# A change to a kernel

A Trainium2 kernel in raw Bass. Each change is traced through the code before it is run; then its result is given, and at the end why.

## The inputs

From the reference program:

~~~python
D_MODEL = 1024
BATCH = 1
SEQ = 256
DEPTH = 2
GRID_W = 64
CTX_LEN = 256
N_MIXERS = 2
N_HEADS = 16
HEAD_DIM = D_MODEL // N_HEADS
NA_KH = 8
NA_KW = 16
NA_QCB = NA_KW
NA_KCB = 2 * NA_KW
WA_KV_HEADS = 4
WA_GROUPS = N_HEADS // WA_KV_HEADS
WA_WINDOW = 128
WA_BLOCK = 128
D_FF = 2816
FFN_RES = 0.5
ROPE_BASE = 10000.0
N_MOD = 9
ALPHA = (2 * DEPTH) ** 0.25
BETA = (8 * DEPTH) ** -0.25
LN_EPS = 1e-5
NEG_INF = -1e30
N_NA_LAYERS = (DEPTH + 1) // 2
N_WA_LAYERS = DEPTH // 2
SGU_HEADS = 4
SGU_HEAD_DIM = 64
SGU_W = SGU_HEADS * SGU_HEAD_DIM
CHUNK = 128
FNET_GROUPS = 4
FNET_GROUP_DIM = 64
FNET_W = FNET_GROUPS * FNET_GROUP_DIM
MLA_HEADS = 4
QK_NOPE_DIM = 128
QK_ROPE_DIM = 64
QK_DIM = QK_NOPE_DIM + QK_ROPE_DIM
V_DIM = 128
Q_LORA = 256
KV_LORA = 128
MLA_W = MLA_HEADS * V_DIM
Q_BLOCK = 128
ROPE_THETA = 10000.0
OFF_U = 0
OFF_V = OFF_U + SGU_W
OFF_F = OFF_V + SGU_W
OFF_Q = OFF_F + FNET_W
OFF_KV = OFF_Q + Q_LORA
OFF_KR = OFF_KV + KV_LORA
N_EXPERTS = 16
EPS = 1e-6
def setup_inputs(seed=0):
    out = dict(first_inputs(seed))
    for name, value in second_inputs(seed + 1).items():
        if name != "x":
            out[name + "_2"] = value
    return out
def setup_inputs(seed=0):
    import zlib
    import numpy as np
    out = dict(_drawn_inputs(seed))
    spreads = {}
    factors = {'ctx': 3.528,
     'b_mod': 7.356,
     'na_rpb': 8.0,
     'wa_sinks': 8.0,
     'ctx_2': 3.392,
     'b_ada_2': 4.233,
     'sgu_norm_2': 8.0,
     'b_sgu_2': 8.0,
     'q_lora_norm_2': 8.0,
     'kv_lora_norm_2': 8.0,
     'q_norm_2': 8.0,
     'k_norm_2': 8.0}
    for name, (base, spread) in spreads.items():
        noise = np.random.default_rng([zlib.crc32(name.encode()), seed]).standard_normal(out[name].shape)
        drawn = base * np.exp(spread * noise) if base else spread * noise
        out[name] = __import__('jax').numpy.asarray(drawn.astype(out[name].dtype))
    for name, factor in factors.items():
        out[name] = (out[name] * factor).astype(out[name].dtype)
    return out
~~~

## The kernel

This version passes the check below. Parts that the changes do not touch are left out, as marked.

~~~python
# ... lines 1 to 4 stand in the diff
from concourse import mybir
F32 = mybir.dt.float32
F32R = mybir.dt.float32r
ALU = mybir.AluOpType
ACT = mybir.ActivationFunctionType
AXX = mybir.AxisListType.X
ds = bass.ds
P = 128
D = 1024
KD = D // P
S = 256
C = 256
T = S + C
LAT, CTX = slice(0, S), slice(S, T)
GROUPS = (LAT, CTX)
NORM_BANKS = (4, 6)
DEPTH = 2
FF = 2816
FT = FF // P
HALVES = ((0, 12), (12, 10))
GRID_W = 64
ROWS = S // GRID_W
HEADS = 16
HD = 64
NA_KH, NA_KW = 8, 16
RPB_PAD = 48
RPB_W = 2 * NA_KW - 1 + 2 * RPB_PAD
ALPHA = float((2 * DEPTH) ** 0.25)
LN_EPS, RMS_EPS = 1e-5, 1e-6
NEG = -1e30
RING = 4
AHEAD = 3
MOD_RING = 4
MOD_COLS = 1024
FIRST_BLOCKS = 2
RIDERS = (
    ((("w_mod", 0, 2, 2, 2, 2), ("w_ada_2", 1, 3, 1, 1, 1)), (("w_mod", 0, 6, 1, 2, 4),),
     (("w_mod", 0, 4, 2, 2, 2), ("w_ada_2", 1, 4, 1, 1, 1)), (("w_mod", 0, 7, 1, 2, 4),)),
    ((("w_mod", 0, 8, 1, 2, 2), ("w_mod", 1, 0, 1, 2, 2), ("w_mod", 1, 7, 1, 1, 1)), (("w_mod", 1, 3, 1, 2, 2), ("w_mod", 1, 5, 1, 1, 2)),
     (("w_mod", 1, 1, 2, 2, 2), ("w_ada_2", 1, 2, 1, 1, 1)), (("w_mod", 1, 4, 1, 2, 4),)),
    ((("w_ada_2", 1, 0, 2, 2, 2), ("w_mod", 1, 8, 1, 1, 1)), (("w_ada_2", 0, 3, 1, 2, 2), ("w_mod", 1, 6, 1, 1, 2)),
     (("w_ada_2", 0, 0, 2, 2, 2), ("w_ada_2", 1, 5, 1, 1, 1)), (("w_ada_2", 0, 4, 1, 2, 4),)),
# ... lines 47 to 53 left out
RING_SLOTS = tuple(tuple(2 * r + e for r in ring for e in range(2)) for ring in ((5, 6, 0, 1, 2, 3, 4), (7, 5, 6, 0, 1, 2, 3, 4)))
EXPERT_UNIT = 2048
# ... lines 56 to 62 left out
    at, out = 0, {}
# ... lines 64 to 74 left out
        at, w = lay[name]
# ... lines 76 to 125 left out
for _i, _tile in enumerate(VEC_TILES):
# ... lines 127 to 130 left out
class Counts:
    def __init__(self, sems, start=()):
        self.sems, self.n, self.var, self.last = sems, dict(start), {}, None
    def sem(self, key):
        return self.sems[key.split(":")[0]]
    def value(self, key, more=0):
        return self.n.get(key, 0) + self.var.get(key, 0) + more
    def next(self, key, k=1):
        self.n[key] = self.n.get(key, 0) + k
        return self.sem(key), self.value(key)
    def peek(self, key, more=0):
        return self.sem(key), self.value(key, more)
    def filled(self, b):
        return self.sems[f"bank_ready{b}"], self.value(f"bank_read{b}")
# ... lines 145 to 153 left out
        before = dict(self.n)
# ... lines 155 to 167 left out
SEMS = (
# ... lines 169 to 183 left out
    + [f"expert_full{r}" for r in range(len(RING_SLOTS[1]))]
# ... lines 185 to 190 left out
def ffn_loops(riders):
    yield "up", 0, 0, 1, 1, None
    for half, (_, nf) in enumerate(HALVES):
        for kind, first, last, ridden in (("up", 1 - half, nf // 2, riders[2 * half]), ("down", 0, KD // 2, riders[2 * half + 1])):
# ... lines 195 to 200 left out
N_LOADS = DEPTH + 4 + 2 + 1 + 1 + 6 + 4
def build(nc, a, out):
# ... lines 203 to 205 left out
    def at(name, shape, dt, offset):
        return nc.alloc_sbuf_tensor_at(name, shape, dt, offset=offset)
# ... lines 208 to 213 left out
    ring_at = top[0]
# ... lines 215 to 220 left out
    big = top[0]
# ... lines 222 to 230 left out
    eps_ln, eps_rms, eps_eps = small[:, 61:62], small[:, 62:63], small[:, 63:64]
    sinks, nsinks = small[:, 8:24], small[:, 24:40]
    KB = 1024
    hsum = tmp[:, 3, :]
    vrow = at("vrow", [P, 4, P], F32, big)
    xtok = at("xtok", [P, 4, D], F32, big + 2 * KB)
    hhi = at("hhi", [P, 12, T], F32R, big)
    hlo = at("hlo", [P, 12, T], F32R, big + 24 * KB)
    hm = at("hm", [P, KD, T], F32, big + 48 * KB)
    mrow = at("mrow", [P, MOD_COLS // 4], F32, big + 48 * KB)
    acc = at("acc", [P, 2, MOD_COLS], F32, big + 52 * KB)
    first_row = at("first_row", [P, MOD_COLS // 4], F32, big + 34 * KB)
    ctx_in = at("ctx_in", [P, KD, T], F32, xin_at + 16 * KB)
    aohi = at("aohi", [P, KD, T], F32R, big)
    aolo = at("aolo", [P, KD, T], F32R, big + 16 * KB)
    qW = at("qW", [P, 4, S], F32, big + 32 * KB)
    kW = at("kW", [P, 2, T], F32, big + 36 * KB)
    vF = at("vF", [P, T], F32, big + 40 * KB)
    vW = at("vW", [P, 2, 4, P], F32, big + 42 * KB)
    masked = at("masked", [P, 2, T + 8], F32, big + 46 * KB)
    pTW = at("pTW", [P, 2, 4, S], F32, big + 56 * KB)
    qN = at("qN", [P, 2, T], F32, big + 32 * KB)
    kN = at("kN", [P, 2, T], F32, big + 36 * KB)
    vN = at("vN", [P, 2, 4, P], F32, big + 40 * KB)
    vT = at("vT", [P, T], F32, big + 44 * KB)
    probN = [at("probN0", [P, 2, T], F32, big + 46 * KB), tmp[:, 0:2, :]]
    pTN = [at(f"pTN{g}", [P, 2, 4 - 2 * g, S], F32, big + o * KB) for g, o in enumerate((50, 58))]
    gate_row = tables[:, lay["dft_n"][0]:lay["dft_n"][0] + D]
    outT = at("outT", [P, 2, D], F32, big)
    px = at("px", [P, 9, T], F32, big)
    vtok = at("vtok", [P, 4, 2 * P], F32, big + 8 * KB)
    fd = at("fd", [P, 4, 4 * P], F32, big + 12 * KB)
    wsT = tmp[:, 2, :].rearrange("p (h c) -> p h c", c=P)
    kr_raw = tmp[:, 3, :]
    gated = at("gated", [P, 2, 2, P], F32, big + 18 * KB)
    qn = at("qn", [P, 4, T], F32, big + 20 * KB)
    qr = at("qr", [P, 2, T], F32, big + 28 * KB)
    kn = at("kn", [P, 4, T], F32, big + 32 * KB)
    kr = at("kr", [P, 2, T], F32, big + 40 * KB)
    vt = at("vt", [P, 4, T], F32, big + 44 * KB)
    sq = at("sq", [P, 6, T], F32, big + 52 * KB)
# ... lines 272 to 279 stand in the diff
    ohw = tmp
    small_at = top[0]
    mod_ring = at("mod_ring", [P, MOD_RING, MOD_COLS], F32, small_at)
    first_mod = [at(f"first_mod{i}", [P, KD // 2, MOD_COLS], F32, o) for i, o in enumerate(
        (xin_at, xin_at + 16 * KB, small_at, big + 18 * KB))]
    assert small_at + 16 * KB <= nc.sbuf_usable_end
    probW = [at(f"probW{i}", [P, 2, T + 8], F32, o) for i, o in enumerate((big + 51 * KB, small_at))]
    bt = [at(f"bt{i}", [P, 2, 2, T], F32, small_at + 8 * KB * i) for i in range(2)]
    assert small_at + 16 * KB <= nc.sbuf_usable_end
    wuq = new("wuq", [P, 2, 768])
    wukv = new("wukv", [P, D])
    wsgu = new("wsgu", [P, 4, P])
    bsgu = new("bsgu", [P, 2, P])
    wr = new("wr", [P, KD, N_EXP])
    st = at("st", [P, N_EXP // 2, S], F32, small_at)
    aff = new("aff", [P, 4, 2 * N_EXP])
    top8 = new("top8", [P, 8])
    wr_scaled = new("wr_scaled", [P, 2, KD, 2 * N_EXP])
    spread_cols = new("spread_cols", [P, KD, 4, KD])
    gains = new("gains", [P, 4, KD])
    shifted = new("shifted", [P, 2, N_EXP])
    tok_stat = new("tok_stat", [P, 4, 4])
    oh = at("oh", [P, 4, N_EXP, CAP], F32R, small_at)
    ysb = at("ysb", [P, D], F32, small_at + 8 * KB)
    hid = wr_scaled.rearrange("p g k e -> p (g k e)")
    hid_at = tables_at + 4 * lay["wa_mask"][0]
    hidT = at("hidT", [P, 4, P], F32, hid_at)
    sg = at("sg", [P, D_EXP], F32, hid_at + 2 * KB)
    def tab(name, *cols):
        at0, w = lay[name]
        return tables[:, at0:at0 + w] if not cols else tables[:, at0 + cols[0]:at0 + cols[1]]
    def v(name, i=0, n=None):
        tile, row, cnt = VEC[name]
        return vec[:, tile, row + i:row + i + (cnt - i if n is None else n)]
    MOD_IN = (0, 1, 0, 2)
    def mcol(m, j, k, g):
        return mod[:, MOD_IN[m], j * KD + k, g:g + 1]
    SHIFT1, SCALE1, GATE1, SHIFT2, SCALE2, GATE2, SHIFT3, SCALE3, GATE3 = range(9)
    with ExitStack() as ctx:
        s = {name: ctx.enter_context(nc.semaphore(name)) for name in SEMS}
        bank = [ctx.enter_context(nc.psum_tensor(f"bank{b}", [P, T], F32)) for b in range(8)]
# ... lines 321 to 326 left out
        def coming_products(n):
            if n < 3:
                return range(8 * n, 8 * n + 8)
            at0 = 24 + 6 * (n - 3)
            return range(at0, min(at0 + 6, 24 * (KD - 1)))
        def tiles_done(n):
            return [i // KD % 3 for i in coming_products(n) if i % KD == KD - 1]
        def mirrored(x):
            v = x.rearrange("p (r c) -> p r c", c=GRID_W)
            steps = [list(d) for d in v.ap]
            steps[2][0] = -steps[2][0]
            return bass.AP(v.tensor, v.offset + GRID_W - 1, steps)
        WA_STEPS = 16
        WA_COMING = {-1: ("q", 2, 0, KD), 0: ("q", 3, 0, KD), 1: ("k", 1, 0, KD // 2), 2: ("k", 1, KD // 2, KD), 3: ("q", 4, 0, KD),
                     4: ("q", 5, 0, KD), 6: ("v", 1, 0, KD // 2), 7: ("v", 1, KD // 2, KD), 8: ("q", 6, 0, KD), 9: ("q", 7, 0, KD)}
        WA_TURNS = {0: (0, "q", 2), 2: (1, "q", 3), 3: (1, "k", 1), 4: (0, "q", 4), 5: (0, "q", 5), 8: (0, "v", 1), 9: (0, "q", 6), 10: (1, "q", 7)}
        ROPED = [("k", 0), ("q", 0), ("q", 1)] + [x[1:] for _, x in sorted(WA_TURNS.items()) if x[1] != "v"]
        NA_BEGUN = {27: [(0, k) for k in range(5)], 28: [(0, 5)] + [(1, k) for k in range(3)], 29: [(1, k) for k in range(3, 6)] + [(0, 6)],
                    30: [(1, 6)] + [(2, k) for k in range(3)], 31: [(2, k) for k in range(3, 7)]}
        WA_BEGUN = {10: [(0, k) for k in (0, 2, 1, 3)], 11: [(1, k) for k in (0, 2, 1, 3)], 12: [(2, k) for k in (0, 2, 1, 3)],
                    13: [(0, 4), (0, 6)], 14: [(1, 4), (1, 6)], 15: [(2, 4), (2, 6)]}
        MLA_BEGUN = ({3: [(0, 2), (0, 3)], 4: [(1, 2), (1, 3)], 5: [(0, 0), (0, 1)], 6: [(1, 0), (1, 1), (0, 4)], 7: [(0, 5), (1, 4), (1, 5)]},
                     {1: [(0, 2), (0, 3)], 2: [(1, 2), (1, 3), (0, 0), (0, 1)], 3: [(1, 0), (1, 1), (0, 4), (0, 5), (1, 4), (1, 5)]})
        MLA_SPLIT = ((3, 5), (1, 2))
        WA_LOADS = [1, 1, 1, 2, 2] + [2 if WA_COMING[n_][0] == "q" else 1 for n_ in sorted(WA_COMING) if WA_COMING[n_][3] == KD]
        def two_heads(j):
            first = j // 4 * 8 + j % 4
            return first, first + 5 - 2 * (j % 2)
        def outputs(x, j):
            tile = j // 4 * 4 + j % 4 // 2
            return x[:, tile:tile + 3:2, LAT]
        def roped(kind, j):
            return kW[:, j, LAT] if kind == "k" else qW[:, j % 4, :]
        IN_ORDER = (8, 6, 7, 9, 4, 5, 2, 3, 0, 1)
        def mla_steps(ctx_too):
            for pair in range(MLA_HEADS // 2):
                for g in range(2 if ctx_too else 1):
                    for tt in range(2):
                        yield pair, g, tt, 4 - 2 * g, tt == 1 and g == int(ctx_too)
        def gather_bank(g, k, groups):
            return 4 + k % 2 + 2 * g if groups == 2 else 4 + k % 4
# ... lines 368 to 387 stand in the diff
            if kind == "up":
                return [(s["up_used"], done)]
            lat = 2 * (l * PAIRS + p) + part + 1
            return [(s[f"down_used{i}"], lat), (s[f"down_used{2 + i}"], lat)]
        @block.sync
        def _(sp):
            n = Counts(s)
            unit_no = [0]
            def unit(src, width):
                slot = unit_no[0] % RING
                unit_no[0] += 1
                sp.wait_ge(*n.next("split_ready"))
                kt, cols = src.shape[1], src.shape[2]
                dst = raw[:, slot, 0:kt * cols].rearrange("p (k c) -> p k c", k=kt)
                sp.dma_start(dst, src).then_inc(s[f"raw_full{slot}"], 16)
            def up_down(w_in, w_out, riders, after_three=None):
                wi = w_in.rearrange("(k p) n -> p k n", p=P)
                wo = w_out.rearrange("(k p) n -> p k n", p=P)
                for kind, half, start, times, reps, rider in ffn_loops(riders):
                    f0, nf = HALVES[half]
                    with n.loop(sp, times, dict(split_ready=4 * reps)) as i:
                        for u in range(4 * reps):
                            rep, q = u // 4, u % 4
                            if after_three and q == 3:
                                after_three()
                                after_three = None
                            if kind == "up":
                                f, part = q // 2, q % 2
                                unit(wi[:, :, ds(i * (256 * reps) + ((f0 + 2 * (start + rep) + f) * P + part * FF), P)], 1024)
                            else:
                                d, part = q // 2, q % 2
                                k0 = f0 + part * (nf // 2)
                                unit(wo[:, k0:k0 + nf // 2, ds(i * (256 * reps) + (2 * (start + rep) + d) * P, P)], nf // 2 * P)
            def columns(w, tiles):
                view = w.rearrange("(k p) n -> p k n", p=P)
                with n.loop(sp, tiles // 4, dict(split_ready=4)) as i:
                    for j in range(4):
                        unit(view[:, :, ds(i * 512 + j * P, P)], 1024)
            sp.wait_ge(*n.next("zeroed"))
            for name in ("c", "c_ctx", "c_2", "c_ctx_2"):
                tile, row, cnt = VEC[name]
                src = a[name] if name in ("c_ctx", "c_ctx_2") else a[name][0]
                sp.dma_start(vrow[row:row + cnt, tile, :], src.rearrange("(r c) -> r c", c=P)).then_inc(s["inputs_loaded"], 16)
            sp.dma_start(tables[:, 0:P], a["tables"][:, 0:P]).then_inc(s["inputs_loaded"], 16)
            first = a["w_mod"][0].rearrange("(h k p) n -> h p k n", k=KD // 2, p=P)
            def first_block(i):
                for half in range(2):
                    sp.dma_start(first_mod[2 * i + half][:, :, :], first[half][:, :, i * MOD_COLS:(i + 1) * MOD_COLS])\
                        .then_inc(s[f"mod_first{2 * i + half}"], 16)
            first_block(0)
            for g, name in enumerate(("x", "ctx")):
                sp.dma_start(xtok[:, 2 * g:2 * g + 2, :],
                             a[name][0].rearrange("(t p) d -> p t d", p=P)).then_inc(s["tokens_loaded"], 16)
            def scale_and_tables():
                at0 = lay["fold"][0]
                sp.dma_start(tables[:, at0:], a["tables"][:, at0:]).then_inc(s["fold_loaded"], 16)
                first_block(1)
                sp.dma_start(tables[:, P:at0], a["tables"][:, P:at0]).then_inc(s["tables_loaded"], 16)
            for l in range(DEPTH):
                if l == 0:
                    up_down(a["ffn_w_in"][0, 0], a["ffn_w_out"][0, 0], RIDERS[0], scale_and_tables)
                else:
                    up_down(a["ffn_w_in"][1, 0], a["ffn_w_out"][1, 0], RIDERS[2])
                if l == 0:
                    w = a["na_w_qkv"][0].rearrange("(k p) n -> p k n", p=P)
                    with n.loop(sp, 2, dict(split_ready=12)) as i:
                        for j in range(4):
                            for part in range(3):
                                unit(w[:, :, ds(i * 512 + (j * P + part * D), P)], 1024)
                    columns(a["na_w_o"][0], KD)
                else:
                    w = a["wa_w_qkv"][0].rearrange("(k p) n -> p k n", p=P)
                    def two_queries(j):
                        slot = unit_no[0] % RING
                        unit_no[0] += 1
                        sp.wait_ge(*n.next("split_ready"))
                        dst = raw[:, slot, :].rearrange("p (k c) -> p k c", k=KD)
                        for e, head in enumerate(two_heads(j)):
                            sp.dma_start(dst[:, :, e * HD:(e + 1) * HD], w[:, :, head * HD:(head + 1) * HD]).then_inc(s[f"raw_full{slot}"], 16)
                    def keys_or_values(first):
                        unit(w[:, :, D + first * P:D + (first + 1) * P], 1024)
                    keys_or_values(0)
                    keys_or_values(2)
                    two_queries(0)
                    two_queries(1)
                    for step_no in sorted(WA_COMING):
                        kind, j, first, _ = WA_COMING[step_no]
                        if kind == "q":
                            two_queries(j)
                        elif first == 0:
                            keys_or_values(j + 2 * (kind == "v"))
                    columns(a["wa_w_o"][0], KD)
                up_down(a["ffn_w_in"][l, 1], a["ffn_w_out"][l, 1], RIDERS[2 * l + 1])
            for l in range(DEPTH):
                w = a["w_in_2"][l].rearrange("(k p) n -> p k n", p=P)
                for j in IN_ORDER:
                    unit(a["w_kr"][l].rearrange("(k p) n -> p k n", p=P) if j == 9 else w[:, :, j * P:(j + 1) * P], 1024)
# ... lines 485 to 495 stand in the diff
                        sp.wait_ge(s["split_ready"], RING + issued)
                    elif slot == 2:
                        sp.wait_ge(s["units_done"], RING + issued)
                    if kind == "down":
# ... lines 500 to 506 stand in the diff
                            sp.wait_ge(sem, value)
            for half in range(2):
                for t, key in enumerate(("out_ready", "out_copied")):
                    sp.wait_ge(*n.next(key))
                    part = slice(half * 512, (half + 1) * 512)
                    sp.dma_start(out[0, t * P:(t + 1) * P, part], outT[:, t, part]).then_inc(s["stored"], 16)
            sp.wait_ge(*n.next("stored", 4 * 16))
        @block.tensor
        def _(pe):
            n = Counts(s, {"split_ready:use": RING, "macs_done": MACS_AHEAD})
            use_no = [0]
            pe.sem_inc(s["units_done"], RING)
            pe.sem_inc(s["row_summed"], 4)
            for b in range(8):
                pe.sem_inc(s[f"bank_read{b}"], 1)
            def acquire(b):
                pe.wait_ge(*n.next(f"bank_read{b}:free"))
            def evacuated(b):
                pe.wait_ge(*n.peek(f"bank_read{b}:free", 1))
            def passed():
                pe.sem_inc(s["pe_passed"], 1)
            def unit():
                slot = use_no[0] % RING
                use_no[0] += 1
                pe.wait_ge(*n.next("split_ready:use"))
                return slot
            def warm(b, times, width=S):
                evacuated(b)
                for _ in range(times):
                    pe.matmul(bank[b][:, 0:width], tab("ident"), tables[:, 0:width], start=True, stop=True, skip_group_check=True)
            def mod_step(b, k, weights, name="w_mod"):
                cond = conds[:, int(name == "w_ada_2")]
                four = weights.rearrange("p (j q c) -> p q j c", j=2, q=4)
                for q in range(4):
                    pe.matmul(bank[b][32 * q:32 * q + 32, 0:MOD_COLS // 4], cond[:, k, :], four[:, q],
                              start=(k == 0), stop=(k == KD - 1), skip_group_check=True).then_inc(s[f"mod_used{q}"], 1)
            def turn_row(b, row, read=None):
                for j in range(2):
                    mm = pe.matmul(bank[b][:, 8 * j:8 * j + 8], row[:, j * P:(j + 1) * P], tab("fold"), start=True, stop=True,
                                   skip_group_check=True)
                    if j == 0 and read is not None:
                        mm.then_inc(s[f"bank_ready{read}"], 1)
                mm.then_inc(s[f"bank_ready{b}"], 1)
            def first_mods():
                for i in range(FIRST_BLOCKS):
                    acquire(i)
                    for k in range(KD):
                        part = 2 * i + k // (KD // 2)
                        if k % (KD // 2) == 0:
                            pe.wait_ge(*n.next(f"mod_first{part}", 16))
                        mod_step(i, k, first_mod[part][:, k % (KD // 2), :])
# ... lines 558 to 563 left out
            def product(b, slot, kt, k0, hi, lo, cols, first, last, x_wait=False, done="units_done", w0=0):
                for k in range(kt):
                    if x_wait:
                        pe.wait_ge(*n.next("x_ready"))
                    wh, wl = (w[:, slot, (w0 + k) * P:(w0 + k + 1) * P] for w in (whi, wlo))
# ... lines 569 to 595 left out
            def first_products(banks, all_cols, before, spare, width=S):
# ... lines 597 to 601 left out
                for k in range(KD):
                    pe.wait_ge(s["x_ready"], before + k + 1)
                    for b, slot in zip(banks, slots):
                        cols = all_cols[b] if isinstance(all_cols, tuple) else all_cols
                        wh, wl = (w[:, slot, k * P:(k + 1) * P] for w in (whi, wlo))
# ... lines 607 to 616 left out
            def mean_of(g):
# ... lines 618 to 621 left out
                for j, x in enumerate(summed):
# ... lines 623 to 643 left out
            def stop_by_halves(tiles, lat_banks, ctx_banks, hi, lo, turn=None):
                slots = []
                for parts, b in zip(tiles, lat_banks):
                    acquire(b)
                    for j, (k0, kt) in enumerate(parts):
# ... lines 649 to 653 left out
                for i, (parts, b) in enumerate(zip(tiles, ctx_banks)):
                    acquire(b)
                    for j, (k0, kt) in enumerate(parts):
                        slot, last = slots[i * len(parts) + j], j == len(parts) - 1
                        if i + j == 0:
                            product(b, slot, 3, k0, hi, lo, CTX, True, False, done=None)
                            mean_of(0)
                            product(b, slot, kt - 3, k0 + 3, hi, lo, CTX, False, last, w0=3)
                        else:
                            product(b, slot, kt, k0, hi, lo, CTX, j == 0, last)
# ... lines 664 to 667 left out
            def products_by_halves(banks, lat_only=None):
                before = input_tiles(2)
                slots = []
                def tile(b, slot, g, k, last, done):
                    wh, wl = (w[:, slot, k * P:(k + 1) * P] for w in (whi, wlo))
# ... lines 673 to 682 left out
                for g in range(2):
                    for k in range(KD):
                        pe.wait_ge(s["x_ready"], before + g * KD + k + 1)
                        for j, b in enumerate(banks[:2]):
# ... lines 687 to 696 left out
            def up_down(cols, riders, new_cond=False, new_context=False, by_halves=False):
                before = None if by_halves else input_tiles()
                for kind, half, start, times, reps, rider in ffn_loops(riders):
# ... lines 700 to 702 left out
                    if new_context and (kind, half, start) == ("down", 0, 0):
# ... lines 704 to 710 left out
                    if kind == "down" and start == 0:
# ... lines 712 to 714 left out
                    used = [0, 1, 2, 3] if kind == "up" else [0, 1]
                    loop = {"split_ready:use": 4 * reps, **{f"bank_read{b}:free": reps for b in used}, **{f"bank_read{b}:free": 1 for b in [6, 7] * m},
                            **{f"mod_full{r}": 16 * m * KD // MOD_RING for r in range(MOD_RING)}, "macs_done": rider[3] * KD if on_dve else 0}
                    with n.loop(pe, times, loop):
                        if kind == "up" and half == 0 and start == 0:
# ... lines 720 to 727 left out
                            continue
                        divided = cols.stop == T and (kind, half) == ("down", 1)
                        for u in range(4 * reps):
# ... lines 731 to 743 left out
                            if kind == "up":
                                acquire(q)
                                product(q, unit(), KD, 0, xhi, xlo, cols, True, True)
                            else:
                                b, part = q // 2, q % 2
                                if part == 0:
# ... lines 750 to 752 left out
                                product(b, unit(), nf // 2, part * (nf // 2), hhi, hlo, cols, part == 0, part == 1)
# ... lines 754 to 875 left out
            def window():
# ... lines 877 to 879 left out
                def scores(n_):
                    j, tt = n_ // 2, n_ % 2
                    if tt == 0:
                        pe.wait_ge(s["q_ready"], rope0 + ROPED.index(("q", j)) + 1)
# ... lines 884 to 897 left out
                def coming(n_):
                    kind, t, k0, k1 = WA_COMING[n_]
                    b = "kvq".index(kind)
# ... lines 901 to 986 left out
            for l in range(DEPTH):
                ctx_too = l < DEPTH - 1
# ... lines 989 to 1006 left out
            def small_product(b, pairs, o=slice(0, T), rows=slice(0, P), acq=True, ready=True):
                if acq:
                    acquire(b)
                for j, (lhs, rhs) in enumerate(pairs):
# ... lines 1011 to 1013 left out
            for l in range(DEPTH):
                ctx_too = l < DEPTH - 1
# ... lines 1016 to 1088 left out
                for j, x in enumerate((qr[:, 0, LAT], qr[:, 1, LAT], kr[:, 0, LAT], kr[:, 1, LAT])):
# ... lines 1090 to 1114 left out
                def fourier(i):
                    acquire(i)
                    for g in range(len(tts) // 2):
                        for part in range(2):
                            for t in range(2):
                                mm = pe.matmul(bank[i][:, g * S:(g + 1) * S], fd[:, 2 * g + t, i * S + part * P:i * S + (part + 1) * P],
                                               tab("dft_n", (2 * part + t) * S, (2 * part + t + 1) * S),
                                               start=(part + t == 0), stop=(part + t == 2), skip_group_check=True)
                    mm.then_inc(s["mixed"], 1)
                def gate(half):
# ... lines 1125 to 1174 left out
                gate(0)
                for n_, (pair, g, tt, nk, last) in enumerate(steps):
# ... lines 1177 to 1188 left out
                    if n_ == 0 and ctx_too:
                        gate(1)
# ... lines 1191 to 1275 left out
                def gate_up(p, i, steps=range(KD)):
                    if steps.start == 0:
                        acquire(i)
                    for j in steps:
                        if j % 4 == 0:
                            names = [(kind, i, j // 4) for kind in ("gate", "up")]
                            slots = [expert_slot(l, p, name)[1] for name in names]
                            for name in names:
                                pe.wait_ge(*expert_full(l, p, name))
                        for g in range(groups if p + i == 0 else 0):
                            pe.wait_ge(*placed[g, j])
                        for part, done in enumerate(("gate_used", "up_used")):
                            mm = pe.matmul(bank[i][part * HD:part * HD + ns, :], gathered[l][:, j, 2 * p + i, 0:ns],
                                           experts[slots[part]][:, j % 4 * 512:(j % 4 + 1) * 512],
# ... lines 1290 to 1298 left out
                def down(p):
# ... lines 1300 to 1302 left out
                    for j in range(4):
                        if j % 2 == 0:
                            names = [("down", i, j // 2) for i in range(2)]
                            slots = [expert_slot(l, p, name)[1] for name in names]
                            for name in names:
                                pe.wait_ge(*expert_full(l, p, name))
                        for half in range(groups):
                            for t in range(4):
                                i = t % 2
                                g, part = (t // 2, half) if ctx_too else (0, t // 2)
                                mm = pe.matmul(bank[2 + part][t * CAP:(t + 1) * CAP, :], hidT[:, j, i * HD + g * CAP:i * HD + (g + 1) * CAP],
                                               experts[slots[i]][:, j % 2 * D + part * 512:j % 2 * D + (part + 1) * 512],
# ... lines 1315 to 1323 left out
                def add_outputs(p, rounds):
                    for r in rounds:
# ... lines 1326 to 1328 left out
                        mm = pe.matmul(bank[4 + r][:, :], st[0:HD, p, t * P:(t + 1) * P], ysb[0:HD, half * 512:(half + 1) * 512],
                                       start=False, stop=(p == PAIRS - 1), skip_group_check=True)
                        if p == PAIRS - 1:
# ... lines 1332 to 1365 left out
                for p in range(PAIRS):
# ... lines 1367 to 1384 left out
                    down(p)
                combine(PAIRS - 1, range(4))
        @block.scalar
        def _(act):
# ... lines 1389 to 1391 left out
            loads = deque()
# ... lines 1393 to 1397 left out
            def split():
# ... lines 1399 to 1401 left out
                slot = split_no[0] % RING
                split_no[0] += 1
                act.wait_ge(*n.next(f"raw_full{slot}", 16 * (loads.popleft() if loads else 1)))
                act.wait_ge(*n.next("units_done:free"))
                act.activation(whi[:, slot, :], raw[:, slot, :], ACT.Copy).then_inc(*n.mark("hi_ready"))
# ... lines 1407 to 1413 left out
            def condition(name):
                tile, row, cnt = VEC[name]
                src = vec[:, tile, row:row + 2 * KD].rearrange("p (g k) -> p k g", g=2)
                own()
                act.activation(conds[:, int(name != "c"), :, 0:2], src, ACT.Silu).then_inc(*n.mark("cond_ready"))
# ... lines 1419 to 1436 left out
            def input_of(src, scale, bias, cols, split_too=True):
                groups = [(g, c) for g, c in enumerate(GROUPS) if c.start < cols.stop]
                written = []
                for k in range(KD + 1):
                    if k < KD:
                        act.wait_ge(*n.next("scaled"))
                        for g, c in groups:
                            x = 1.0 if scale is None else scale(k, g)
                            act.activation(hm[:, k, c], src[:, k, c], ACT.Identity, bias=bias(k, g), scale=x)\
# ... lines 1446 to 1450 left out
            def halves_modulated(m, scale):
                for g, c in enumerate(GROUPS):
# ... lines 1453 to 1485 left out
            def up_down(cols, riders, next_loads=()):
                for kind, half, start, times, reps, rider in ffn_loops(riders):
                    m = rider is not None
                    on_dve = m and rider[3] > 0
                    used = [0, 1, 2, 3] if kind == "up" else [0, 1]
                    last = next_loads and (kind, half) == ("down", 1)
                    assert not last or times == 1
                    for runs in (times,):
                        with n.loop(act, runs, strides(reps, **{f"bank_read{b}": reps for b in used}, **{f"bank_read{b}": 1 for b in [6, 7] * m},
                                                       **{f"mod_used{q}": KD * (m and not on_dve) for q in range(4)}, row_summed=4 * on_dve)):
                            for step_no in range(2 * reps):
# ... lines 1497 to 1499 left out
                                if cols.stop == T and (kind, half) == ("down", 1) and step_no == 2 * reps - 2:
# ... lines 1501 to 1511 left out
                                if kind == "up":
# ... lines 1513 to 1531 left out
            def neighbourhood():
# ... lines 1533 to 1552 left out
                for n_ in range(STEPS):
                    pair, g, tt, nk = step(n_)
                    for e in range(2):
                        act.wait_ge(*n.filled(5 + e))
                        src = bank[5 + e][:, 0:nk * P].rearrange("p (k q) -> p k q", q=P)
                        act.activation(pTN[g][:, e, :, tt * P:(tt + 1) * P], src, ACT.Copy).then_inc(*n.mark(f"bank_read{5 + e}"))
# ... lines 1559 to 1576 left out
            def window():
# ... lines 1578 to 1605 left out
                for n_ in range(WA_STEPS):
# ... lines 1607 to 1609 left out
                    for e in range(2):
                        act.wait_ge(*n.filled(5 + e))
                        src = bank[5 + e][:, :].rearrange("p (k q) -> p k q", q=P)
                        act.activation(pTW[:, e, :, tt * P:(tt + 1) * P], src, ACT.Copy).then_inc(*n.mark(f"bank_read{5 + e}"))
# ... lines 1614 to 1618 left out
                    if ends:
                        kind, t, _, _ = WA_COMING[n_]
                        act.wait_ge(*n.next("units_done"))
                        move(kind, t, "kvq".index(kind))
# ... lines 1623 to 1629 left out
            def out_projection(by_halves):
                if by_halves:
                    for i, b in enumerate((0, 1, 2, 3, 0, 1)):
# ... lines 1633 to 1647 left out
            for l in range(DEPTH):
# ... lines 1649 to 1651 left out
            for name, src in (("b_ada", a["b_ada_2"].rearrange("l (r c) -> (l r) c", c=P)), ("sgu", a["sgu_norm_2"].rearrange("l (r c) -> (l r) c", c=P)),
# ... lines 1653 to 1655 left out
                act.dma_start(vrow[row:row + cnt, tile, :], src).then_inc(s["inputs_loaded"], 16)
            for name, src in (("qr", a["q_norm_2"][:, P:QK_DIM]), ("kr", a["k_norm_2"][:, P:QK_DIM])):
                tile, row, cnt = VEC[name]
                for e in range(2):
                    act.dma_start(vrow[row:row + cnt, tile, e * HD:(e + 1) * HD], src).then_inc(s["inputs_loaded"], 16)
# ... lines 1661 to 1674 left out
            for l in range(DEPTH):
                ctx_too = l < DEPTH - 1
# ... lines 1677 to 1709 left out
            def copy(b, dst, src):
                act.wait_ge(*n.filled(b))
                act.activation(dst, src, ACT.Copy).then_inc(*n.mark(f"bank_read{b}"))
            n.next("h_ready", 7)
            for l in range(DEPTH):
                ctx_too = l < DEPTH - 1
# ... lines 1716 to 1796 left out
                for n_, (pair, g, tt, nk, last) in enumerate(steps):
                    for e in range(2):
                        act.wait_ge(*n.filled(5 + e))
                        src = bank[5 + e][:, 0:nk * P].rearrange("p (k q) -> p k q", q=P)
                        act.activation(pT2[:, e, 0:nk, tt * P:(tt + 1) * P], src, ACT.Copy).then_inc(*n.mark(f"bank_read{5 + e}"))
# ... lines 1802 to 1827 left out
                for i in range(2 * nt):
                    tt, half, b = i // 2, i % 2, 5 + i % 3
                    act.wait_ge(*n.filled(b))
                    src = bank[b][:, :].rearrange("p (a j) -> p j a", j=KD)
                    dst = (slice(0, P), slice(0, KD), tt, slice(half * HD, (half + 1) * HD))
                    act.activation(token_parts[l][2][dst], src, ACT.Copy, scale=inverse[:, tt:tt + 1]).then_inc(*n.mark("act"))
                    act.activation(token_parts[l][0][dst], src, ACT.Copy, scale=inverse[:, tt:tt + 1]).then_inc(*n.mark("token_hi"))
# ... lines 1835 to 1846 left out
                for k in range(KD):
# ... lines 1848 to 1851 left out
                    for g, b in enumerate(banks):
# ... lines 1853 to 1869 left out
                for p in range(PAIRS):
# ... lines 1871 to 1911 left out
        def _(dve):
# ... lines 1913 to 1920 left out
            def split():
# ... lines 1922 to 1924 left out
                slot = split_no[0] % RING
                split_no[0] += 1
                dve.wait_ge(*n.next("hi_ready"))
                dve.tensor_tensor(wlo[:, slot, :], raw[:, slot, :], whi[:, slot, :].bitcast(F32), ALU.subtract)\
# ... lines 1929 to 1945 left out
            def row_slices(rider, first, count):
                name, _, _, conds_n = rider
                for k in range(first, first + count):
# ... lines 1949 to 1973 left out
            def modulate(m, shift, scale):
                for k in range(KD + 1):
                    if k < KD:
                        for g, cols in enumerate(GROUPS):
# ... lines 1978 to 1994 left out
            def residual(b, m, gate, k, cols):
                groups = GROUPS if cols.stop == T else (LAT,)
                for g, gc in enumerate(groups):
# ... lines 1998 to 2000 left out
                    dve.scalar_tensor_tensor(x, bank[b][:, gc].unsqueeze(1), mod[:, MOD_IN[m], ds(gate * KD + k, 1), g], x, ALU.mult, ALU.add)\
                        .then_inc(*n.mark(f"bank_read{b}" if last else "dve"))
            def halved_residual(g, b, m, gate, k):
# ... lines 2004 to 2006 left out
                dve.scalar_tensor_tensor(x, bank[b][:, gc].unsqueeze(1), mod[:, MOD_IN[m], gate * KD + k:gate * KD + k + 1, g], x, ALU.mult, ALU.add)\
# ... lines 2008 to 2023 left out
            def stop_by_halves(ks, parts, lat_banks, ctx_banks, m, gate, norm, then, finish, early=0, rider=None):
                for _ in range(early):
                    split()
                for b, k in zip(lat_banks, ks):
                    dve.wait_ge(*n.next("half_made"))
                    halved_residual(0, b, m, gate, k)
# ... lines 2030 to 2038 left out
                for j, (b, k) in enumerate(zip(ctx_banks, ks)):
                    dve.wait_ge(*n.next("units_done", parts))
                    halved_residual(1, b, m, gate, k)
# ... lines 2042 to 2048 left out
                for g, c in enumerate(GROUPS):
# ... lines 2050 to 2064 left out
            def up_down(cols, m, gate, riders, norm, gate_rides=False, new_context=False, stop=None):
                scale_residual(cols, *norm)
                more = 1 if cols.stop == T else 0
                for kind, half, start, times, reps, rider in ffn_loops(riders):
                    rides = rider is not None
                    on_dve = rides and rider[3] > 0
                    used = [0, 1, 2, 3] if kind == "up" else [0, 1]
                    adding = kind == "down" and half == 1
                    divided = stop and adding
                    own_steps = 2 * reps if kind == "up" else (2 * more + 2 * adding) * reps
                    if new_context and (kind, half, start) == ("down", 0, 0):
# ... lines 2076 to 2078 left out
                    if gate_rides and kind == "down" and half == 0 and start == 0:
                        finish_mods(m, (), (gate,))
# ... lines 2081 to 2083 left out
                    with n.loop(dve, times, strides(reps, dve=own_steps, hidden_ready=2 * reps if kind == "up" else 0,
# ... lines 2085 to 2087 left out
                        for step_no in range(2 * reps):
                            rep, f = step_no // 2, step_no % 2
                            if divided and step_no == 2 * reps - 2:
                                split()
                                stop_by_halves((KD - 2, KD - 1), 2, (0, 1), (2, 3), m, gate, *stop, rider=(rider[0], rider[1], rider[2]))
# ... lines 2093 to 2098 left out
                            elif kind == "down":
# ... lines 2100 to 2105 left out
                            if kind == "down":
                                k = i * (2 * reps) + (2 * (start + rep) + f)
                                residual(f, m, gate, k, cols)
# ... lines 2109 to 2112 left out
                                continue
# ... lines 2114 to 2245 left out
            def window():
# ... lines 2247 to 2289 left out
                for n_ in range(WA_STEPS):
# ... lines 2291 to 2299 left out
                    if n_ in WA_COMING and WA_COMING[n_][3] == KD:
                        split()
                        n.next("units_done")
                        n.next(f"bank_read{'kvq'.index(WA_COMING[n_][0])}")
# ... lines 2304 to 2349 left out
            for l in range(DEPTH):
                ctx_too = l < DEPTH - 1
# ... lines 2352 to 2374 left out
            def rms_modulate(m, scale, cols, split_too):
                own()
                dve.sem_inc(*n.mark("h_ready"))
                groups = [(g, c) for g, c in enumerate(GROUPS) if c.start < cols.stop]
# ... lines 2379 to 2390 left out
            def copy(b, dst, src, key=None):
                dve.wait_ge(*n.filled(b))
                own()
                dve.tensor_copy(dst, src).then_inc(*n.mark(key or f"bank_read{b}"))
            own()
            dve.sem_inc(*n.mark("h_ready"))
            for l in range(DEPTH):
                ctx_too = l < DEPTH - 1
# ... lines 2399 to 2442 left out
                for j, x in enumerate((qr[:, 0, LAT], qr[:, 1, LAT], kr[:, 0, LAT], kr[:, 1, LAT])):
# ... lines 2444 to 2464 left out
                def gate(half):
# ... lines 2466 to 2494 left out
                for n_, (pair, g, tt, nk, last) in enumerate(steps):
# ... lines 2496 to 2500 left out
                    if n_ < len(tts) // 2:
                        gate(n_)
# ... lines 2503 to 2572 left out
                for k in range(KD):
# ... lines 2574 to 2577 left out
                    for g, b in enumerate(banks):
# ... lines 2579 to 2597 left out
                for p in range(PAIRS):
# ... lines 2599 to 2614 left out
                    if ctx_too:
                        n.next("bank_read2")
                        dve.tensor_copy(ysb[0:nt * CAP, 512:D], bank[3][P - nt * CAP:P, :]).then_inc(*n.mark("bank_read3"))
                        continue
                    if p == 0:
                        dve.wait_ge(*n.next("gate_moved"))
                    for half, rows in enumerate((slice(0, HD), slice(HD, P))):
# ... lines 2622 to 2636 left out
        def _(pool):
            n = Counts(s, {**BANKS, **{f"mod_used{q}": FIRST_BLOCKS * KD - MOD_RING for q in range(4)}, "macs_done": MACS_AHEAD})
            def ride(riders):
                for kind, half, start, times, reps, rider in ffn_loops(riders):
                    if rider is None:
                        continue
                    name, rl, block, conds_n = rider
                    rows = a[name][rl].rearrange("(k p) n -> k p n", p=P)
                    if conds_n:
# ... lines 2646 to 2653 left out
                        continue
# ... lines 2655 to 2674 left out
            with n.loop(pool, 2, dict(bank_read7=4, bias_loaded=8 * 64, bias_ready=8)) as i:
                for f in range(4):
                    pool.wait_ge(*n.peek("bank_read7", -1))
                    for e in range(2):
                        for t in range(2):
                            for r2 in range(2):
# ... lines 2681 to 2684 left out
                                src = bass.AP(rpb.tensor, rows.offset, [[1, GRID_W], [RPB_W, ROWS], [1, GRID_W]])
                                pool.dma_start(bt[f % 2][r2 * GRID_W:(r2 + 1) * GRID_W, e, t, 0:S].rearrange("p (r c) -> p r c", c=GRID_W),
                                               src).then_inc(s["bias_loaded"], 16)
# ... lines 2688 to 2705 left out
            for l in range(DEPTH):
                if l:
                    pool.wait_ge(*n.next("h_ready", 2))
                for dst, src in (
# ... lines 2710 to 2715 left out
                    pool.dma_start(dst, src).then_inc(s["small_loaded"], 16)
# ... lines 2717 to 2721 left out
                for g in range(groups):
                    pool.tensor_tensor(wr_scaled[:, g, :, 0:N_EXP], wr[:, :, :], mod[:, m, 4 * KD:5 * KD, g].unsqueeze(2).broadcast_to([P, KD, N_EXP]), ALU.mult)\
                        .then_inc(s["consts_in"], 1)
                    for i, j in enumerate((4, 3)):
# ... lines 2726 to 2733 left out
                for tt in range(2 * groups):
                    pool.wait_ge(*n.next("oh_ready"))
                    pool.tensor_tensor(ohw[:, tt, :].rearrange("p (e s) -> p e s", s=CAP), oh[:, tt, :, :].bitcast(F32),
                                       aff[:, order.index(tt), 0:N_EXP].unsqueeze(2).broadcast_to([P, N_EXP, CAP]), ALU.mult).then_inc(s["ohw_ready"], 1)
def lay_out(inputs):
# ... lines 2739 to 2742 left out
    arrays["w_kr"] = np.ascontiguousarray(np.repeat(arrays["w_in_2"][:, :, None, IN_W - QK_ROPE:], 2, 2).reshape(DEPTH, D, P))
    arrays["tables"] = make_tables()
    return arrays
def kernel(**inputs):
    import concourse.bacc as bacc
    from concourse.bass_utils import run_bass_kernel_spmd
# ... lines 2749 to 2755 left out
~~~

## The check

Each version is built for the chip and then run in the instruction-level simulator with its race detector on. The run must end, and the outputs must be finite and agree with the reference within bounds. A version can fail by a data race, a semaphore race, a deadlock, NaN or inf, wrong values, a read of memory that it has not written, or a refusal by the build. The simulator fills memory that was never written with NaN and refuses most reads of bytes that still belong to an earlier tile.

## Change 1, to the kernel above

~~~diff
--- before.py
+++ after.py
@@ -1,4 +1,4 @@
-from collections import deque
+from collections import Counter, deque
 from contextlib import ExitStack, contextmanager
 import numpy as np
 import concourse.bass as bass
@@ -272,8 +272,9 @@
     prob2 = at("prob2", [P, 2, T], F32, big + 52 * KB)
     pT2 = at("pT2", [P, 2, 4, S], F32, big + 56 * KB)
     gathered = [at(f"gathered{l}", [P, KD, N_EXP, (2 - l) * CAP], F32, big) for l in range(DEPTH)]
-    experts = [at(f"experts{2 * r + e}", [P, EXPERT_UNIT], F32, o + 8 * KB * e)
-               for r, o in enumerate([ring_at + 16 * KB * r for r in range(5)] + [big + 48 * KB, big + 32 * KB, big + 16 * KB]) for e in range(2)]
+    slots_at = [ring_at + 16 * KB * r for r in range(5)] + [big + 48 * KB, big + 32 * KB, big + 16 * KB]
+    matrices = [at(f"matrices{r}", [P, 2 * EXPERT_UNIT], F32, o) for r, o in enumerate(slots_at)]
+    experts = [matrices[r][:, e * EXPERT_UNIT:(e + 1) * EXPERT_UNIT] for r in range(len(slots_at)) for e in range(2)]
     tokens = [at(f"tokens{l}", [P, KD, 2, 4 - 2 * l, P], F32R, big) for l in range(DEPTH)]
     tokens_f = [at(f"tokens_f{l}", [P, KD, 2, 4 - 2 * l, P], F32, big) for l in range(DEPTH)]
     token_parts = [(tokens[l][:, :, 0], tokens[l][:, :, 1], tokens_f[l][:, :, 1]) for l in range(DEPTH)]
@@ -368,20 +369,36 @@
         def by_half(groups):
             return [2 * g + t for t in range(2) for g in range(groups)]
         PAIRS = N_EXP // 2
-        PAIR_UNITS = [(kind, i, part) for i in range(2) for part in range(2) for kind in ("gate", "up")]\
+        PIECES = [(kind, i, part) for i in range(2) for part in range(2) for kind in ("gate", "up")]\
             + [("down", i, part) for part in range(2) for i in range(2)]
-        LAYER_UNITS = PAIRS * len(PAIR_UNITS)
+        MATRICES = [(kind, i, part) for i in range(2) for kind in ("gate", "up") for part in range(2)]\
+            + [("down", i, part) for i in range(2) for part in range(2)]
+        PIECE_PAIRS = (0, PAIRS - 1)
+        N_PIECES = len(PIECES)
+        LAYER_UNITS = PAIRS * N_PIECES
+        def pair_units(p):
+            return PIECES if p in PIECE_PAIRS else MATRICES
         def expert_slot(l, p, name):
-            u = p * len(PAIR_UNITS) + PAIR_UNITS.index(name)
+            u = p * N_PIECES + pair_units(p).index(name)
             return u, RING_SLOTS[l][u % len(RING_SLOTS[l])]
+        def landings():
+            table, count = {}, Counter()
+            for l in range(DEPTH):
+                for p in range(PAIRS):
+                    for name in pair_units(p):
+                        slot = expert_slot(l, p, name)[1]
+                        if p not in PIECE_PAIRS:
+                            slot -= slot % 2
+                        if p in PIECE_PAIRS or name[2] == 0:
+                            count[slot] += 16
+                        table[l, p, name] = (s[f"expert_full{slot}"], count[slot])
+            return table
+        LANDED = landings()
         def expert_full(l, p, name):
-            u, slot = expert_slot(l, p, name)
-            earlier = 0
-            if l and slot in RING_SLOTS[0]:
-                earlier = len(range(RING_SLOTS[0].index(slot), LAYER_UNITS, len(RING_SLOTS[0])))
-            return s[f"expert_full{slot}"], 16 * (earlier + u // len(RING_SLOTS[l]) + 1)
+            return LANDED[l, p, name]
         def expert_used(l, u):
-            p, (kind, i, part) = u // len(PAIR_UNITS), PAIR_UNITS[u % len(PAIR_UNITS)]
+            p = u // N_PIECES
+            kind, i, part = pair_units(p)[u % N_PIECES]
             done = 2 * (l * N_EXP + 2 * p + i) + part + 1
             if kind == "gate":
                 return [(s["gate_used"], done)]
@@ -485,11 +502,16 @@
                 columns(a["w_out_2"][l], KD)
                 issued, ring = n.n["split_ready"], RING_SLOTS[l]
                 for u in range(LAYER_UNITS):
-                    p, (kind, i, part) = u // len(PAIR_UNITS), PAIR_UNITS[u % len(PAIR_UNITS)]
+                    p = u // N_PIECES
+                    kind, i, part = pair_units(p)[u % N_PIECES]
+                    whole = p not in PIECE_PAIRS
+                    if whole and part:
+                        continue
                     e, slot = 2 * p + i, ring[u % len(ring)]
                     if u >= len(ring):
-                        for sem, value in expert_used(l, u - len(ring)):
-                            sp.wait_ge(sem, value)
+                        for v_ in range(u, u + 1 + whole):
+                            for sem, value in expert_used(l, v_ - len(ring)):
+                                sp.wait_ge(sem, value)
                     elif u == 0:
                         sp.wait_ge(s["units_done"], RING + issued - (KD - 1))
                     elif slot == 0:
@@ -500,7 +522,10 @@
                         src = a["w_down_2"][l, e].rearrange("(p j) d -> p (j d)", p=P)
                     else:
                         src = a["w_gate_2" if kind == "gate" else "w_up_2"][l, e].rearrange("(p j) f -> p (j f)", p=P)
-                    sp.dma_start(experts[slot][:, :], src[:, part * EXPERT_UNIT:(part + 1) * EXPERT_UNIT]).then_inc(s[f"expert_full{slot}"], 16)
+                    if whole:
+                        sp.dma_start(matrices[slot // 2][:, :], src).then_inc(s[f"expert_full{slot}"], 16)
+                    else:
+                        sp.dma_start(experts[slot][:, :], src[:, part * EXPERT_UNIT:(part + 1) * EXPERT_UNIT]).then_inc(s[f"expert_full{slot}"], 16)
                 if l < DEPTH - 1:
                     for u in range(LAYER_UNITS - len(ring), LAYER_UNITS):
                         for sem, value in expert_used(l, u):
~~~

### Trace

1. The diff in order.
 - The import gains `Counter`.
 - `experts` stop being 16 separate 8 KiB tensors. They become halves of 8 tensors `matrices{r}`, 16 KiB per partition each, at `slots_at`.
 - `PAIR_UNITS` becomes `PIECES` (pairs 0 and 7) and `MATRICES` (pairs 1 to 6). `pair_units`, `landings`, `LANDED` and new `expert_full` and `expert_used` follow.
 - The sync loop skips odd units of whole pairs, waits for two old units, and sends one 4096-column DMA into `matrices[slot // 2]`. It increments `expert_full` of the even slot only.

2. Addresses. The old tensor 2r+e sat at o + 8 KiB·e. Now `matrices[r][:, e * EXPERT_UNIT:(e + 1) * EXPERT_UNIT]` with 2048 fp32 (8 KiB) starts at the same byte. r runs 0 to 7 over `slots_at`, and no bytes are added. `experts[slots[part]][:, j % 4 * 512:...]` now indexes a slice, as the kernel already does with `cond[:, k, :]`.

3. Does a whole load fit in shape and order? Gate/up: 1024 rows give j = 8 and f = 512, so `p (j f)` is 4096 wide. Down: 512 rows give j = 4 and d = 1024, so 4096 again. The destination `[P, 4096]` matches. Columns 0:2048 go to the even half (part 0) and 2048:4096 to the odd half (part 1), which are the slices the piece form used.

4. Do both parts fall in one matrix? In `MATRICES`, parts 0 and 1 are neighbours at indices (0,1), (2,3) up to (10,11), and each pair starts at 12p, which is even. Both rings have even length. `RING_SLOTS[0]` is 10,11,12,13,0..9 (14 entries) and `RING_SLOTS[1]` is 14,15,10,11,12,13,0..9 (16 entries), so an even u lands on slot 2r and u+1 on 2r+1 with no wrap between. Layer 0, u = 12: ring index 12, slot 8, `matrices[4]`, covering slots 8 and 9. The reader's `expert_slot` gives 8 for (gate,0,0) and 9 for (gate,0,1). These agree.

5. First fills. The waits for fresh space are tied to u == 0, slot == 0 and slot == 2. Layer 0 has slot 0 at u = 4 and slot 2 at u = 6; layer 1 has them at u = 6 and u = 8. All are in pair 0, still in pieces. Does the larger first-fill load at u = 12 (slot 9 included) skip a wait? Old u = 13 had slot 9, u < 14, and matched no branch, so it was issued right behind u = 12 with no wait of its own. In layer 1, u = 12 takes slots 6,7 and u = 14 takes 8,9; the odd ones again had no wait. No removed iteration carried a first-fill wait.

6. Reuse waits, `for v_ in range(u, u + 1 + whole)`. Layer 0:
 - u = 14 (pair 1, up 0) waits for units 0 and 1. `pair_units(0)` names them (gate,0,0) and (up,0,0), giving gate_used ≥ 1 and up_used ≥ 1. These held slots 10 and 11, exactly the bytes overwritten.
 - u = 24 (pair 2) waits for units 10 and 11, (down,0,1) and (down,1,1) of pair 0: down_used0..3 ≥ 2.
 - u = 48 (pair 4, gate 0) waits for 34 and 35, pair 2 indices 10 and 11: (down,1,0) and (down,1,1).
 - u = 84 (pair 7, piece, slot 10) waits for unit 70, (down,1,0) of pair 5. Slot 11 waits at u = 85 for unit 71, (down,1,1).
 - u = 95 waits for unit 81, pair 6 index 9, (down,0,1).
 The skipped odd units' waits are all folded into the even one. In layer 1, u = 16 waits for units 0 and 1 of layer 1; u = 84 waits for 68.

7. Between layers the printed loop waits for `expert_used` of units 82 to 95, the last occupant of each of 14 slots. Units 82 and 83 use the `MATRICES` names and 84 to 95 the `PIECES` names. Layer 1 therefore enters with slots 0 to 13 free; slots 14 and 15 get their first fill in pieces.

8. Semaphore values. `landings` walks in issue order. Slot 10 in layer 0: u = 0 piece gives 16, whole u = 14, 28, 42, 56, 70 give 32 to 96, piece u = 84 gives 112. Slot 11: u = 1 gives 16, then nothing until u = 85 gives 32. The issuer increments `expert_full{slot}` with the even slot for whole loads, so real counts match. Part 1 looks up slot 11, subtracts 1, adds nothing and gets slot 10's current count. `count` is not reset between layers, and neither are the semaphores.

9. Can a mixed semaphore let a reader through early? Unit 71 (part 1) waits for expert_full10 ≥ 96, while piece u = 84 may already add toward 112. That piece is issued only after unit 70 was used, and unit 70's matmul followed the PE's own wait for 96, so the whole 16 KiB had landed. The piece writes slot 10 only; slot 11 waits for unit 71. Two loads are never in flight together on one `expert_full`, which answers the Trainium skill's DMA page warning on a shared semaphore reaching its count from a later transfer's engines.

10. Deadlock? `gate_up` waits for the gate and up of one half, so a use of pair index 0 needs loads to index 2 (whole unit 2,3). `down` needs both down matrices, to index 11. A load at u needs uses at u-14 and u-13. The order of `gate_up` and `down` among pairs is in left-out lines. Even if all of gate_up(p+1) came before down(p), its last load is 12+6 = 18, needing indices 4 and 5 of pair p, which are gate 1 in `MATRICES` and (gate,1,0),(up,1,0) in `PIECES`: work of gate_up(p). Load 12 of pair p+1 needs indices 10 and 11 of pair p-1, a finished down. For p = 6 to 7, pieces to index 7 reach unit 19, needing index 5. With 16 slots the slack is larger. No cycle appears.

11. Names and limits. `s` exists before `landings()` runs, and `PAIRS` precedes it. No printed line still uses `PAIR_UNITS`. Values stay at or below the old scale, about 16 × 13. Each partition's run is one contiguous 16 KiB, so the descriptor count is small.

12. Weighing. The riskiest access is a whole load overwriting an odd half still being read, and `for v_ in range(u, u + 1 + whole)` closes it. The mixed count is closed by `slot -= slot % 2` with the part-0-only increment. Nothing traced fails; the remaining doubt is in left-out PE lines. The forecast is a pass.

Verdict before the run: it passes the check (chance of passing: 90 in 100).

### Result

The version passed the check. It also gave the right result on a Trainium2 chip.

## Why change 1 passed

A near version read memory that it had not written, or went out of bounds:

~~~text
RuntimeError: Attempt to read data for sbuf tensor experts8_109 (id: 66) accessed memory that's potentially conflicting with
  - matrices4_121 (line 207, 
~~~

From that version to this one:

~~~diff
--- before.py
+++ after.py
@@ -274,6 +274,6 @@
     gathered = [at(f"gathered{l}", [P, KD, N_EXP, (2 - l) * CAP], F32, big) for l in range(DEPTH)]
     slots_at = [ring_at + 16 * KB * r for r in range(5)] + [big + 48 * KB, big + 32 * KB, big + 16 * KB]
-    experts = [at(f"experts{2 * r + e}", [P, EXPERT_UNIT], F32, o + 8 * KB * e) for r, o in enumerate(slots_at) for e in range(2)]
     matrices = [at(f"matrices{r}", [P, 2 * EXPERT_UNIT], F32, o) for r, o in enumerate(slots_at)]
+    experts = [matrices[r][:, e * EXPERT_UNIT:(e + 1) * EXPERT_UNIT] for r in range(len(slots_at)) for e in range(2)]
     tokens = [at(f"tokens{l}", [P, KD, 2, 4 - 2 * l, P], F32R, big) for l in range(DEPTH)]
     tokens_f = [at(f"tokens_f{l}", [P, KD, 2, 4 - 2 * l, P], F32, big) for l in range(DEPTH)]
~~~

A load of 16 KiB per partition and the matmul reads of its two 8 KiB halves must name the same bytes through the same tensor. Unit 12 of layer 0 is the first whole one: it takes slot 8, and `sp.dma_start(matrices[slot // 2][:, :], src)` fills `matrices[4]`. The tensor engine then reads through `experts[slots[part]]`, that is `experts[8]`.

Here `experts` is built from `matrices[r][:, e * EXPERT_UNIT:(e + 1) * EXPERT_UNIT]`, so the read belongs to the tensor that was written. In the near version `at(f"experts{2 * r + e}", ...)` made separate tensors at the same offsets. Its run stopped at a read of `experts8`, in conflict with `matrices4`. That is the pair unit 12 gives, and addresses, waits and counts are the same in both versions. The rule comes from the message and the check's statement that most reads of bytes that still belong to an earlier tile are refused.

The rest holds by the code. Both rings have even length and parts 0 and 1 are neighbours in `MATRICES`, so a matrix never wraps. `for v_ in range(u, u + 1 + whole)` waits for the old users of both halves, and `slot -= slot % 2` sends both readers to the semaphore that the load raises. The near version's bytes are those of this one, so harm on a chip looks unlikely; not run.

The trace in hindsight. The forecast was right. Steps 4, 6, 8 and 9 decided it: pairing, folded reuse waits, the counts 16 to 112 on slot 10, and no two loads in flight on one semaphore. All recount correctly. One gap: step 2 shows the slice has the right bytes, yet never asks under which tensor name the whole load writes and the matmul reads, which is where the near version failed. Step 10 left the order of `gate_up` and `down` open because those lines are left out; the run ended, which settles that no deadlock occurs in the simulator, and the right result on a chip agrees.

To carry over. When one load is widened to fill what several raw tensors at fixed offsets held, check that every reader takes a slice of the tensor the load writes, besides checking that addresses, reuse waits and semaphore counts match.
